# Rework of three phase seams in the mixture-of-experts decode kernel: placement of the per-layer-embedding products at the start of the expert rounds, the last down-projection load and row scatter, and the gate normalisation and final residual

A Trainium2 kernel in raw Bass, reviewed for correctness before it was run.

## The reference

~~~python
import jax, jax.numpy as jnp
from jax import lax
import numpy as np
D_MODEL = 1024
BATCH = 1
SEQ = 256
DEPTH = 1
DEC_BATCH = 8
DEC_SEQ = 8
PAST_LEN = 2048
PAGE_SIZE = 128
MIX_WIDTH = D_MODEL
POOL_WIDTH = MIX_WIDTH // 2
GMLP_WIDTH = MIX_WIDTH - POOL_WIDTH
POOL_WINDOWS = (2, 4, 8, 16)
N_POOL_GROUPS = len(POOL_WINDOWS)
POOL_GROUP = POOL_WIDTH // N_POOL_GROUPS
POOL_HIST = max(POOL_WINDOWS) - 1
CHUNK = 128
N_GMLP_HEADS = 4
GMLP_HEAD = GMLP_WIDTH // N_GMLP_HEADS
IN_WIDTH = POOL_WIDTH + 2 * GMLP_WIDTH
N_EXPERT_GROUPS = 4
EXPERTS_PER_GROUP = 8
N_EXPERTS = N_EXPERT_GROUPS * EXPERTS_PER_GROUP
TOP_K_INNER = 2
D_EXPERT = D_MODEL // 2
PLE_DIM = 256
EPS = 1e-6
kernel_name = 'hybrid_pool_gmlp_hmoe_decode_step'
def rmsnorm(x, g):
    xf = x.astype(jnp.float32)
    y = xf * lax.rsqrt(jnp.mean(xf * xf, axis=-1, keepdims=True) + EPS) * g.astype(jnp.float32)
    return y.astype(x.dtype)
def layernorm(x, g, b):
    xf = x.astype(jnp.float32)
    mu = jnp.mean(xf, axis=-1, keepdims=True)
    xc = xf - mu
    y = xc * lax.rsqrt(jnp.mean(xc * xc, axis=-1, keepdims=True) + EPS)
    return (y * g.astype(jnp.float32) + b.astype(jnp.float32)).astype(x.dtype)
def pool_mix(a, hist, pos0, w_pool, pool_scale):
    B, L, _ = a.shape
    ext = jnp.concatenate([hist.astype(jnp.float32), a.astype(jnp.float32)], axis=1)
    csum = jnp.concatenate([jnp.zeros((B, 1, POOL_WIDTH), jnp.float32),
                            jnp.cumsum(ext, axis=1)], axis=1)
    pos = pos0 + jnp.arange(L)
    cur = ext[:, POOL_HIST:]
    outs = []
    for gi, w in enumerate(POOL_WINDOWS):
        sl = slice(gi * POOL_GROUP, (gi + 1) * POOL_GROUP)
        win_sum = (csum[:, POOL_HIST + 1:POOL_HIST + 1 + L, sl]
                   - csum[:, POOL_HIST + 1 - w:POOL_HIST + 1 - w + L, sl])
        cnt = jnp.minimum(w, pos + 1).astype(jnp.float32)
        outs.append(win_sum / cnt[None, :, None] - cur[..., sl])
    pooled = jnp.stack(outs, axis=2)
    y = jnp.einsum('blgc,gcd->blgd', pooled, w_pool.astype(jnp.float32)).reshape(B, L, POOL_WIDTH)
    y = y * pool_scale.astype(jnp.float32)
    new_hist = ext[:, -POOL_HIST:]
    return y.astype(a.dtype), new_hist.astype(a.dtype)
def spatial_gate(u, v, w_spatial, b_spatial):
    B, L, _ = u.shape
    Lc = -(-L // CHUNK) * CHUNK
    nc = Lc // CHUNK
    vp = jnp.pad(v, ((0, 0), (0, Lc - L), (0, 0))).reshape(B, nc, CHUNK, N_GMLP_HEADS, GMLP_HEAD)
    mask = jnp.tril(jnp.ones((CHUNK, CHUNK), dtype=bool))
    w = jnp.where(mask[None], w_spatial, jnp.zeros_like(w_spatial))
    mixed = jnp.einsum('hts,bcshd->bcthd', w, vp) + jnp.transpose(b_spatial)[None, None, :, :, None]
    mixed = mixed.reshape(B, Lc, GMLP_WIDTH)[:, :L]
    return u * mixed
def hier_moe(x, w_rg, b_rg, w_re, b_re, w_eg, w_eu, w_ed):
    N = x.shape[0]
    g_logits = (x @ w_rg + b_rg).astype(jnp.float32)
    g_prob = jax.nn.softmax(g_logits, axis=-1)
    _, g_idx = lax.top_k(g_logits, 1)
    e_logits = (x @ w_re + b_re).astype(jnp.float32).reshape(N, N_EXPERT_GROUPS, EXPERTS_PER_GROUP)
    e_sel = jnp.take_along_axis(e_logits, g_idx[:, :, None], axis=1)[:, 0]
    e_val, e_idx = lax.top_k(e_sel, TOP_K_INNER)
    e_w = jax.nn.softmax(e_val, axis=-1) * jnp.take_along_axis(g_prob, g_idx, axis=1)
    flat = g_idx * EXPERTS_PER_GROUP + e_idx
    combine = jnp.sum(jax.nn.one_hot(flat, N_EXPERTS, dtype=jnp.float32) * e_w[..., None], axis=1)
    out = jnp.zeros((N, x.shape[1]), jnp.float32)
    for e in range(N_EXPERTS):
        h = jax.nn.silu(x @ w_eg[e]) * (x @ w_eu[e])
        out = out + combine[:, e:e + 1] * (h @ w_ed[e]).astype(jnp.float32)
    return out.astype(x.dtype)
def decoder_layer(x, p, hist, pos0, g_mix, w_in, w_pool, pool_scale, g_v, b_v, w_spatial,
                  b_spatial, w_out, g_ffn, w_rg, b_rg, w_re, b_re, w_eg, w_eu, w_ed,
                  w_ple, g_ple, w_ple_gate):
    B, L, D = x.shape
    xn = rmsnorm(x, g_mix)
    z = xn @ w_in
    a = z[..., :POOL_WIDTH]
    uv = jax.nn.gelu(z[..., POOL_WIDTH:])
    u = uv[..., :GMLP_WIDTH]
    v = layernorm(uv[..., GMLP_WIDTH:], g_v, b_v)
    pool_out, new_hist = pool_mix(a, hist, pos0, w_pool, pool_scale)
    gmlp_out = spatial_gate(u, v, w_spatial, b_spatial)
    h = x + jnp.concatenate([pool_out, gmlp_out.astype(pool_out.dtype)], axis=-1) @ w_out
    hn = rmsnorm(h, g_ffn).reshape(B * L, D)
    h = h + hier_moe(hn, w_rg, b_rg, w_re, b_re, w_eg, w_eu, w_ed).reshape(B, L, D)
    gate = jax.nn.sigmoid((rmsnorm(h, g_ple) @ w_ple_gate).astype(jnp.float32))
    h = h + ((p @ w_ple).astype(jnp.float32) * gate).astype(h.dtype)
    v_open = v[:, ((L - 1) // CHUNK) * CHUNK:]
    return h, new_hist, v_open
def setup_inputs(seed: int = 0) -> dict:
    key = jax.random.key(seed)
    ks = jax.random.split(key, 32)
    f = jnp.float32
    nrm = lambda k, shape, s: jax.random.normal(k, shape, f) * s
    gain = lambda k, shape: 1.0 + 0.05 * jax.random.normal(k, shape, f)
    return {
        'x_prompt': nrm(ks[0], (BATCH, SEQ, D_MODEL), 1.0),
        'x_sample': nrm(ks[1], (DEC_BATCH, DEC_SEQ, D_MODEL), 1.0),
        'state_pool': nrm(ks[2], (DEPTH, DEC_BATCH, POOL_HIST, POOL_WIDTH), 0.5),
        'p_prompt': nrm(ks[3], (DEPTH, BATCH, SEQ, PLE_DIM), 1.0),
        'p_sample': nrm(ks[4], (DEPTH, DEC_BATCH, DEC_SEQ, PLE_DIM), 1.0),
        'g_mix': gain(ks[5], (DEPTH, D_MODEL)),
        'w_in': nrm(ks[6], (DEPTH, D_MODEL, IN_WIDTH), D_MODEL ** -0.5),
        'w_pool': nrm(ks[7], (DEPTH, N_POOL_GROUPS, POOL_GROUP, POOL_GROUP), POOL_GROUP ** -0.5),
        'pool_scale': gain(ks[8], (DEPTH, POOL_WIDTH)),
        'g_v': gain(ks[9], (DEPTH, GMLP_WIDTH)),
        'b_v': nrm(ks[10], (DEPTH, GMLP_WIDTH), 0.02),
        'w_spatial': nrm(ks[11], (DEPTH, N_GMLP_HEADS, CHUNK, CHUNK), CHUNK ** -0.5),
        'b_spatial': gain(ks[12], (DEPTH, N_GMLP_HEADS, CHUNK)),
        'w_out': nrm(ks[13], (DEPTH, MIX_WIDTH, D_MODEL), MIX_WIDTH ** -0.5),
        'g_ffn': gain(ks[14], (DEPTH, D_MODEL)),
        'w_rg': nrm(ks[15], (DEPTH, D_MODEL, N_EXPERT_GROUPS), D_MODEL ** -0.5),
        'b_rg': nrm(ks[16], (DEPTH, N_EXPERT_GROUPS), 0.01),
        'w_re': nrm(ks[17], (DEPTH, D_MODEL, N_EXPERTS), D_MODEL ** -0.5),
        'b_re': nrm(ks[18], (DEPTH, N_EXPERTS), 0.01),
        'w_eg': nrm(ks[19], (DEPTH, N_EXPERTS, D_MODEL, D_EXPERT), D_MODEL ** -0.5),
        'w_eu': nrm(ks[20], (DEPTH, N_EXPERTS, D_MODEL, D_EXPERT), D_MODEL ** -0.5),
        'w_ed': nrm(ks[21], (DEPTH, N_EXPERTS, D_EXPERT, D_MODEL), D_EXPERT ** -0.5),
        'w_ple': nrm(ks[22], (DEPTH, PLE_DIM, D_MODEL), PLE_DIM ** -0.5),
        'g_ple': gain(ks[23], (DEPTH, D_MODEL)),
        'w_ple_gate': nrm(ks[24], (DEPTH, D_MODEL, D_MODEL), D_MODEL ** -0.5),
        'g_final': gain(ks[25], (D_MODEL,)),
    }
def reference(x_prompt, x_sample, state_pool, p_prompt, p_sample, g_mix, w_in, w_pool,
              pool_scale, g_v, b_v, w_spatial, b_spatial, w_out, g_ffn, w_rg, b_rg, w_re,
              b_re, w_eg, w_eu, w_ed, w_ple, g_ple, w_ple_gate, g_final):
    hp = x_prompt
    hs = x_sample
    zero_hist = jnp.zeros((x_prompt.shape[0], POOL_HIST, POOL_WIDTH), x_prompt.dtype)
    pool_p, pool_s, vchunk_s = [], [], []
    for i in range(DEPTH):
        lw = (g_mix[i], w_in[i], w_pool[i], pool_scale[i], g_v[i], b_v[i], w_spatial[i],
              b_spatial[i], w_out[i], g_ffn[i], w_rg[i], b_rg[i], w_re[i], b_re[i],
              w_eg[i], w_eu[i], w_ed[i], w_ple[i], g_ple[i], w_ple_gate[i])
        hp, hist_p, _ = decoder_layer(hp, p_prompt[i], zero_hist, 0, *lw)
        hs, hist_s, v_s = decoder_layer(hs, p_sample[i], state_pool[i], PAST_LEN, *lw)
        pool_p.append(hist_p)
        pool_s.append(hist_s)
        vchunk_s.append(v_s)
    y_prompt = rmsnorm(hp, g_final)
    y_sample = rmsnorm(hs, g_final)
    new_pool_prompt = jnp.stack(pool_p, axis=0)
    new_pool_sample = jnp.stack(pool_s, axis=0)
    new_vchunk_sample = jnp.stack(vchunk_s, axis=0)
    return (y_prompt, y_sample, new_pool_prompt, new_pool_sample, new_vchunk_sample)
_drawn_inputs = setup_inputs
def setup_inputs(seed=0):
    import zlib
    import numpy as np
    out = dict(_drawn_inputs(seed))
    spreads = {}
    factors = {'b_v': 2.726, 'b_rg': 4.766, 'b_re': 5.126, 'g_ple': 7.73}
    for name, (base, spread) in spreads.items():
        noise = np.random.default_rng([zlib.crc32(name.encode()), seed]).standard_normal(out[name].shape)
        drawn = base * np.exp(spread * noise) if base else spread * noise
        out[name] = __import__('jax').numpy.asarray(drawn.astype(out[name].dtype))
    for name, factor in factors.items():
        out[name] = (out[name] * factor).astype(out[name].dtype)
    return out
~~~

## The kernel before

This version passed the check below.

Parts that the change does not touch are left out, as marked.

~~~python
from contextlib import ExitStack
import numpy as np
import concourse.bass as bass
from concourse import mybir
from concourse.alu_op_type import AluOpType as ALU
ACT = mybir.ActivationFunctionType
AX = mybir.AxisListType
F32 = mybir.dt.float32
F32R = mybir.dt.float32r
BF16 = mybir.dt.bfloat16
I32 = mybir.dt.int32
U32 = mybir.dt.uint32
P = 128
D = 1024
KC = D // P
SEQ, DEC_B, DEC_L = 256, 8, 8
NS = DEC_B * DEC_L
NT = SEQ + NS
TILES = 3
ROWS = [P, P, NS]
W = 512
NG = 4
HIST = 15
EXT_S = SEQ + HIST
EXT_B = HIST + DEC_L
EXT = EXT_S + DEC_B * EXT_B
NE = 32
PLE = 256
EPS = 1e-6
BIG = 3.0e38
SLOTS = 48
PASSES = -(-NT // SLOTS)
HALF = 64
PAIRS = NE // 2
RING = 6
BLOCK = 512
MBLOCKS = 8
UBLOCKS = 4
SBLOCKS = 3
SPLIT = SBLOCKS * BLOCK
UNITS = 12
ROUNDS = PAIRS + 1
HI_RING, LO_RING = 4, 3
NOWHERE = 4096.0
EMPTY = 1024
def need(eng, sem, value):
    if not (isinstance(value, int) and value <= 0):
        eng.wait_ge(sem, value)
# ... lines 49 to 55 left out
def build(nc, x_prompt, x_sample, state_pool, p_prompt, p_sample, g_mix, w_in, w_pool, pool_scale,
# ... lines 57 to 60 left out
    with ctx:
        ctx.enter_context(nc.allow_non_contiguous_dma(reason="small transposed weights"))
        def sem(name):
            return ctx.enter_context(nc.semaphore(name))
        hn_rows = nc.dram_tensor("hn_rows", (NT, D), F32, kind="Internal").ap()
        moe_rows = nc.dram_tensor("moe_rows", (2 * NT, D), F32, kind="Internal").ap()
# ... lines 67 to 74 left out
        def sb(name, shape, dt=F32, stack=ctx):
            return stack.enter_context(nc.sbuf_tensor(name, shape, dt))
# ... lines 77 to 135 left out
        bss = rows[0:1, P + NG * P:P + NG * (P + NS)]
        b_rt = rows[0:1, P + NG * (P + NS):P + NG * (P + NS) + NG + NE]
        hp_out = perm[0:HIST, 0].rearrange("p a b -> p (a b)")[:, 0:W]
        a_new = perm[:, 0, NG:KC, 0:NS]
        hs_out = perm[0:NS, 1].rearrange("p a b -> p (a b)")[:, 0:W]
        junk = win[:, :, :, :].rearrange("p a g n -> p (a g n)")[:, 0:TILES * D].rearrange(
            "p (t d) -> p t d", t=TILES)
        zp = ext[:, :, HIST:EXT_S]
        zs = ext[:, :, EXT_S:EXT].rearrange("p g (b n) -> p g b n", b=DEC_B)
        win_flat = win[:, :, :, :].rearrange("p a g n -> p (a g n)")
        n_sel = TILES * SLOTS * NE // 2
        sel = win_flat[:, 0:n_sel].bitcast(BF16).rearrange("p (t s e) -> p t s e", t=TILES, s=SLOTS)
        at = n_sel + SLOTS * NE // 2
        sel_s = win_flat[:, n_sel:at].bitcast(BF16).rearrange("p (s e) -> p s e", s=SLOTS)
        place_b = win_flat[:, at:at + TILES * NE // 2].bitcast(BF16).rearrange("p (t e) -> p t e", t=TILES)
        at += TILES * NE // 2
        memb = win_flat[:, at:at + TILES * NE // 2].bitcast(BF16).rearrange("p (t e) -> p t e", t=TILES)
        at += TILES * NE // 2
        r_a, r_b = (win_flat[0:SLOTS, at + n * NE:at + (n + 1) * NE] for n in range(2))
# ... lines 155 to 171 left out
        tok_f = cols[:, 68:68 + 2 * TILES].rearrange("p (t c) -> p t c", t=TILES)
        ps = ctx.enter_context(nc.psum_tensor("ps", [P, 8, 512], F32))
        p_gu, p_t, p_y, p_x = ps[:, 0:2, :], ps[:, 2, :], ps[:, 3:5, :], ps[:, 5:7, :]
        IDX, FIRST_IDX, LOGITS, PLACES = 7, 4, 6, 5
        p_t = p_t[:, 0:2 * 4 * SLOTS].rearrange("p (g j s) -> p g j s", g=2, j=4)
        x_in = [sem(f"x_in{t}") for t in range(TILES)]
        g_row_in, p_in, small_in, row_in_s = sem("g_row_in"), sem("p_in"), sem("small_in"), sem("bias_in")
        setup_in, wpl_in = sem("setup_in"), sem("w_pool_in")
        gvb_in, bd_in = sem("gvb_in"), sem("bd_in")
        ple_in = sem("w_ple_in")
        raw_in = [sem(f"raw_in{s}") for s in range(RING)]
        ident_s, const_s, pool_c = sem("ident_ready"), sem("consts_ready"), sem("pool_chain")
        ws_masked, bd_ready = sem("ws_masked"), sem("bd_ready")
        vec_c, pass_c = sem("vector_chain"), sem("pass_chain")
        sq, ms, rt_s = sem("squares_summed"), sem("mean_squares"), sem("roots")
        normed, nT_s, nT_f = sem("rows_normed"), sem("normed_transposed"), sem("transposes_copied")
        pT_s, pT_f, ple_s, ple_f = sem("p_transposed"), sem("pT_copied"), sem("ple_done"), sem("ple_copied")
        ht_s, set_s, hist_f, wsp_f = sem("hist_in_transposed"), sem("setup_transposed"), sem("hist_copied"), sem("wsT_copied")
        a_s, a_f, v_s, v_f, u_s, u_f = (sem(n) for n in (
# ... lines 191 to 201 left out
        pads = sem("pads_zeroed")
        turns = sem("pool_turns")
        pass_done, scattered, experts_done = sem("pass_done"), sem("all_scattered"), sem("experts_done")
        hi_ready, lo_ready, unit_done = sem("hi_ready"), sem("lo_ready"), sem("unit_done")
        gu_copied, t_done, silu_done, h_step, hr_ready = (sem(n) for n in (
            "gate_up_copied", "gate_up_transposed", "silu_done", "hidden_step", "hidden_ready"))
        y_copied, y_added, y_scat = sem("y_copied"), sem("y_added"), sem("y_scattered")
        cur_in, cur_out, x_gath = sem("gather_rows_set"), sem("scatter_rows_set"), sem("x_gathered")
        x_done, xhi_done, xr_ready = sem("x_transposed"), sem("x_high"), sem("x_ready")
        moe_in = [sem(f"moe_in{t}") for t in range(TILES)]
        gate_in, gl_in = sem("gate_in"), sem("last_gains_in")
        h2_s, sq2, ms2, rt2, nrm2 = (sem(n) for n in (
            "moe_added", "squares2", "mean_squares2", "roots2", "rows_normed2"))
        tr2, cp2, gt_s, sig_s, h3_s, y_s, out_s = (sem(n) for n in (
            "transposed2", "copied2", "gate_done", "sigmoid_done", "h_final", "y_ready", "y_stored"))
        block = ctx.enter_context(nc.Block())
        def over_pass(eng, one_pass):
            one_pass(0)
            eng.wait_ge(most_r, 1)
            busiest = eng.value_load(most[0:1, 0:1], min_val=0, max_val=NT)
            with eng.If(busiest > SLOTS):
                with eng.Fori(1, PASSES) as q:
# ... lines 224 to 242 left out
        def _(sp):
# ... lines 244 to 248 left out
            for slot, part in enumerate((0, 2, 1)):
                sp.dma_start(ring[:, slot, :].rearrange("p (k n) -> p k n", k=KC),
                             w_in_v[:, :, part * W:(part + 1) * W]).then_inc(raw_in[slot], 16)
                if slot == 0:
                    for t, r in enumerate(ROWS):
# ... lines 254 to 256 left out
            for s in range(2):
                sp.dma_start(ring[:, 3 + s, :].rearrange("p (k n) -> p k n", k=4),
                             w_out_v[:, 4 * s:4 * s + 4, :]).then_inc(raw_in[3 + s], 16)
            sp.dma_start(w_ple_sb[:, :, :], w_ple[0].rearrange("(p k) n -> p k n", k=2)).then_inc(ple_in, 16)
            sp.wait_ge(normed, 3)
            sp.dma_start(g_row[:, :], g_ffn.partition_broadcast(P).rearrange(
                "q o d -> q (o d)")).then_inc(g_row_in, 16)
            expert_w = [w_eg[0].rearrange("e (p k) n -> e p (k n)", k=KC),
                        w_eu[0].rearrange("e (p k) n -> e p (k n)", k=KC),
                        w_ed[0].rearrange("e (p j) n -> e p (j n)", j=4)]
            def load_round(n, i, q, first, last):
                for slot in range(RING):
                    if has(2 * slot, first, last):
                        sp.wait_ge(wo_s, 3)
                        sp.wait_ge(unit_done, (n - 1) * UNITS + 2 * slot + 2)
                        kind, of_b = ((0, 0), (1, 0), (2, -1), (0, 1), (1, 1), (2, 0))[slot]
                        src = expert_w[kind][bass.ds(i * 2 + of_b, 1), :, :].rearrange("o p n -> (o p) n")
                        sp.dma_start(ring[:, slot, :], src).then_inc(raw_in[slot], 16)
            def store_mixer():
                sp.wait_ge(hst_f, 2)
                sp.dma_start(new_pool_prompt[0, 0], hp_out).then_inc(hst_out, 16)
                sp.dma_start(new_pool_sample[0].rearrange("b r c -> b r c")[:, HIST - DEC_L:HIST, :],
                             hs_out).then_inc(hst_out, 16)
                sp.dma_start(new_pool_sample[0, :, 0:HIST - DEC_L, :],
                             state_pool[0, :, DEC_L:HIST, :]).then_inc(hist_kept, 16)
                sp.wait_ge(v_n, 3)
                sp.dma_start(new_vchunk[0].rearrange("b l w -> (b l) w"), vt[0:NS, 2, :]).then_inc(v_out, 16)
            def store_hn():
                for t, r in enumerate(ROWS):
                    sp.wait_ge(normed, 3 + t + 1)
                    sp.dma_start(hn_rows[t * P:t * P + r, :],
                                 perm[0:r, t].rearrange("p k q -> p (k q)")).then_inc(hn_out, 16)
            def first_round(n, i, q, first, last):
                for slot, tenant, count, kind, e in ((0, a_s, NG, 0, 0), (1, v_s, TILES, 1, 0),
                                                     (5, pl_s, NG, 2, 0), (3, wo_s, TILES, 0, 1),
                                                     (4, wo_s, TILES, 1, 1)):
                    sp.wait_ge(tenant, count)
                    sp.dma_start(ring[:, slot, :], expert_w[kind][e]).then_inc(raw_in[slot], 16)
                    if slot == 1:
                        store_mixer()
# ... lines 297 to 305 left out
            for s in range(2):
                sp.wait_ge(unit_done, UNITS * (PAIRS - 1) + 2 * (3 + s) + 2)
                sp.dma_start(ring[:, 3 + s, :], w_gate_v[:, 4 * D * s:4 * D * (s + 1)]).then_inc(gate_in, 16)
            sp.wait_ge(unit_done, UNITS * PAIRS)
            for c, g in enumerate((g_ple, g_final.rearrange("(o d) -> o d", o=1))):
# ... lines 311 to 317 left out
            for t, r in enumerate(ROWS):
                sp.wait_ge(y_s, t + 1)
                sp.dma_start(y_rows[t], ple[0:r, t, :]).then_inc(out_s, 16)
            sp.wait_ge(out_s, 16 * TILES)
            sp.wait_ge(hst_out, 32)
# ... lines 323 to 325 left out
        def _(pool):
            link = chain(pool, pool_c)
            link(nc.gpsimd.memset(ident[:, :], 0.0))
            nc.gpsimd.affine_select(out=ident[:, :], in_=ident[:, :], compare_op=ALU.not_equal, fill=1.0,
                                    base=0, pattern=[[-1, P]], channel_multiplier=1).then_inc(ident_s, 1)
            link(nc.gpsimd.memset(bd_raw, 0.0))
            for b in range(DEC_B):
# ... lines 333 to 346 left out
            nc.gpsimd.memset(ones, 1.0).then_inc(const_s, 1)
            pool.wait_ge(wsp_f, 2)
            nc.gpsimd.affine_select(out=bd, in_=bd, compare_op=ALU.is_ge, fill=0.0, base=0,
                                    pattern=[[0, NG], [1, NS]], channel_multiplier=-1).then_inc(bd_ready, 1)
            pool.wait_ge(row_in_s, 48)
            nc.gpsimd.tensor_copy(
                bss.rearrange("p (h b l) -> p h b l", h=NG, b=DEC_B),
                bsp[:, :, 0:DEC_L].unsqueeze(2).to_broadcast([1, NG, DEC_B, DEC_L])).then_inc(bd_ready, 1)
            nc.gpsimd.affine_select(out=wsT[:, :, :], in_=wsT[:, :, :], compare_op=ALU.is_ge, fill=0.0,
                                    base=0, pattern=[[0, NG], [1, P]],
                                    channel_multiplier=-1).then_inc(ws_masked, 1)
            pool.wait_ge(pooled, NG + 1)
            pool.wait_ge(hst_s, 1)
            link(nc.gpsimd.memset(ones_b, 1.0))
            link(nc.gpsimd.iota(tok_f[:, :, 0], [[0, TILES]], base=0, channel_multiplier=1,
# ... lines 362 to 370 left out
            def gather(x, i):
                need(pool, x_done, x)
                pool.sem_inc(turns, 1)
                nc.gpsimd.tensor_copy(cur[:, 0:2], row_in[:, bass.ds(i * 2, 2)]).then_inc(cur_in, 1)
                pool.wait_ge(hn_out, 16 * TILES)
                pool.wait_ge(cur_in, x + 1)
                pool.sem_inc(turns, 1)
                for e in range(2):
                    nc.gpsimd.indirect_dma_start(
                        xg[e * SLOTS:(e + 1) * SLOTS, :], None, hn_rows,
                        bass.IndirectOffsetOnAxis(cur[:, e:e + 1].bitcast(U32), 0),
                        bounds_check=NT - 1, oob_is_err=False).then_inc(x_gath, 16)
            def scatter(x, i):
                pool.wait_ge(y_added, x + 1)
                need(pool, y_scat, x * 16)
                pool.sem_inc(turns, 1)
                nc.gpsimd.tensor_copy(cur[:, 2:3], row_out[:, bass.ds(i, 1)]).then_inc(cur_out, 1)
                pool.wait_ge(cur_out, x + 1)
                pool.sem_inc(turns, 1)
                nc.gpsimd.indirect_dma_start(
                    moe_rows, bass.IndirectOffsetOnAxis(cur[:, 2:3].bitcast(U32), 0), yo[:, :], None,
                    bounds_check=2 * NT - 1, oob_is_err=False).then_inc(y_scat, 16)
            def step(n, i, q, first, last):
                if not last:
                    gather(n + 1, i + 1)
                if not first:
                    for e in range(2):
                        scatter((q * PAIRS + i) * 2 - 2 + e, i * 2 - 2 + e)
# ... lines 399 to 403 left out
            def one_pass(q):
                if isinstance(q, int):
                    pool.wait_ge(normed, 6)
                slot_numbers()
                if isinstance(q, int):
                    pool.wait_ge(lg_s, 1)
                    zero(xr[:, :, :, :, SLOTS:HALF].bitcast(F32), xz[:, :, :, SLOTS:P],
                         h32[:, :, SLOTS:P], hr[:, :, :, SLOTS:HALF].bitcast(F32))
                pool.wait_ge(rows_r, 2 * q + 1)
                pool.sem_inc(turns, 1)
                gather(q * ROUNDS, 0)
                pool.wait_ge(rows_r, 2 * q + 2)
                pool.sem_inc(turns, 1)
                over_rounds(pool, q, step)
                pool.wait_ge(y_scat, (q + 1) * (16 * NE))
                pool.sem_inc(turns, 1)
                nc.gpsimd.memset(spare[:, 0:1], 0.0).then_inc(pass_done, 1)
                pool.wait_ge(pass_done, q + 1)
                pool.sem_inc(turns, 1)
            over_pass(pool, one_pass)
            nc.gpsimd.memset(spare[:, 0:1], 0.0).then_inc(scattered, 1)
        @block.tensor
        def _(pe):
# ... lines 427 to 441 left out
            pe.wait_ge(nT_f, 3)
            pe.wait_ge(raw_in[0], 16)
            for g in range(NG):
                for k in range(KC):
# ... lines 446 to 461 left out
            last.then_inc(set_s, 1)
            pe.wait_ge(raw_in[1], 16)
            pe.wait_ge(pT_f, 1)
            pe.wait_ge(hist_f, 1)
            for t, r in enumerate(ROWS):
# ... lines 467 to 469 left out
                last.then_inc(v_s, 1)
            pe.wait_ge(raw_in[2], 16)
            pe.wait_ge(wsp_f, 1)
            for g in range(NG):
# ... lines 474 to 509 left out
            for g in range(NG):
                mm(ps[:, 4 + g, 0:NT], wpl[:, g, :], mixT[:, g, :], start=True, stop=True).then_inc(pl_s, 1)
            pe.wait_ge(raw_in[3], 16)
            pe.wait_ge(raw_in[4], 16)
            pe.wait_ge(pl_f, NG)
            pe.wait_ge(sp_f, 2)
# ... lines 516 to 541 left out
            logits(0)
            turn_hn(2, NS)
            logits(1)
            logits(2)
            def ple_product(n):
                t, half = n // 2, n % 2
                if n == 0:
                    pe.wait_ge(ple_in, 16)
                    pe.wait_ge(nT_f, 6)
                need(pe, ple_f, n - 3)
                for k in range(2):
                    done = mm(ps[0:ROWS[t], n % 4, :], pT[:, k, t * P:t * P + ROWS[t]],
                              w_ple_sb[:, k, half * BLOCK:(half + 1) * BLOCK], start=k == 0, stop=k == 1)
                done.then_inc(ple_s, 1)
            ple_product(0)
            ple_product(1)
            pe.wait_ge(memb_s, 1)
            pe.wait_ge(const_s, 4)
            for t in range(TILES):
                for c in range(t + 1):
                    mm(ps[:, PLACES, t * NE:(t + 1) * NE], before if c == t else ones_b, memb[:, c, :],
# ... lines 563 to 568 left out
            def pick_slots(q):
                for n, (bank, experts_n) in enumerate(((FIRST_IDX, 2), (IDX, NE))):
                    pe.wait_ge(sel_r, 2 * q + n + 1)
                    for e in range(experts_n):
                        for t in range(TILES):
                            last = mm(ps[0:SLOTS, bank, 3 * e:3 * e + 3], sel[:, t, :, e], tok[:, t, :],
                                      start=t == 0, stop=t == TILES - 1)
                    last.then_inc(idx_s, 1)
                    if isinstance(q, int) and n == 0:
                        ple_product(3)
                        ple_product(4)
                    elif isinstance(q, int):
                        ple_product(5)
            def turn_x(x):
                pe.wait_ge(x_gath, (x + 1) * 32)
                for k in range(KC):
                    last = tr(p_x[:, k // 4, (k % 4) * P:(k % 4) * P + 2 * SLOTS],
                              xg[:, k * P:(k + 1) * P])
                last.then_inc(x_done, 1)
            def multiply(n, u, first, last):
                pe.wait_ge(lo_ready, n * UNITS + u + 1)
                slot, e, down = u // 2, u // 6, u % 6 >= 4
                for b in range(UBLOCKS):
# ... lines 592 to 600 left out
                    cut = slice(b * BLOCK, (b + 1) * BLOCK)
                    if b < SBLOCKS:
                        mm(out, parts, hi[:, u % HI_RING, cut], start=begin, stop=False)
                        done = mm(out, parts, lo[:, u % LO_RING, cut], start=False, stop=end)
                    else:
                        done = mm(out, z, ring[:, slot, blk * BLOCK:(blk + 1) * BLOCK],
                                  start=begin, stop=end)
                done.then_inc(unit_done, counted(u, first, last))
            def turn_hidden(x):
                pe.wait_ge(gu_copied, 2 * x + 2)
                need(pe, hr_ready, x)
                for c in range(2):
                    for j in range(4):
                        done = mm(p_t[:, c, j, :], gu[:, c, j, :], fold[:, :], start=True, stop=True)
                done.then_inc(t_done, 1)
            def step(n, i, q, first, last):
                x = (q * PAIRS + i) * 2
                if not last:
                    pe.wait_ge(xr_ready, q * PAIRS + i + 1)
                for u in range(UNITS):
                    if not has(u, first, last):
                        continue
                    if u == 4:
                        pe.wait_ge(hr_ready, x)
                        pe.wait_ge(y_added, x - 1)
                    if u == 10:
                        turn_x(n + 1)
                        pe.wait_ge(hr_ready, x + 1)
                        need(pe, y_added, x)
                    if not last and u == 6:
                        turn_hidden(x)
                    multiply(n, u, first, last)
                if not last:
                    turn_hidden(x + 1)
            def one_pass(q):
                pick_slots(q)
                pe.wait_ge(most_r, 1)
                turn_x(q * ROUNDS)
                pe.wait_ge(pads, 1)
                pe.wait_ge(ple_f, 6)
                over_rounds(pe, q, step)
            over_pass(pe, one_pass)
            for t, r in enumerate(ROWS):
                pe.wait_ge(nrm2, t + 1)
                if t:
                    pe.wait_ge(cp2, t)
                transposes(t, r, 6, r).then_inc(tr2, 1)
                pe.wait_ge(cp2, t + 1)
                if t == 0:
# ... lines 650 to 657 left out
        def _(act):
            acti = nc.scalar.activation
            def norm(t, r, col, s_sq, s_ms, s_rt, base):
                acti(junk[0:r, t, :], h[0:r, t, :], ACT.Square,
                     accum_out=stat[0:r, col, t:t + 1]).then_inc(s_sq, 1)
                act.wait_ge(s_ms, base + t + 1)
                acti(stat[0:r, col + 2, t:t + 1], stat[0:r, col + 1, t:t + 1], ACT.Sqrt).then_inc(s_rt, 1)
            act.wait_ge(vec_c, 1)
            for t, r in enumerate(ROWS):
# ... lines 667 to 677 left out
            act.wait_ge(set_s, 1)
            acti(wsT[:, :, :], ps[:, 3, :].rearrange("p (h t) -> p h t", h=NG), ACT.Copy).then_inc(wsp_f, 1)
            for t, r in enumerate(ROWS):
                act.wait_ge(v_s, t + 1)
                acti(vt[0:r, t, :], ps[0:r, t, :], ACT.Gelu_apprx_tanh).then_inc(v_f, 1)
            act.wait_ge(v_ms, 3)
            acti(stat[:, 6, :], stat[:, 5, :], ACT.Sqrt).then_inc(v_rt, 1)
            for g in range(NG):
                act.wait_ge(u_s, g + 1)
                if g == 0:
                    act.wait_ge(pT_s, 1)
                acti(mixT[:, NG + g, :], ps[:, 3 + g, 0:NT], ACT.Gelu_apprx_tanh).then_inc(u_f, 1)
            act.wait_ge(set_s, 2)
            acti(bd, ps[0:NS, 0, 0:NG * NS].rearrange("p (h t) -> p h t", h=NG), ACT.Copy).then_inc(wsp_f, 1)
            act.wait_ge(small_in, 48)
            for g in range(NG):
                act.wait_ge(pl_s, g + 1)
                acti(mixT[:, g, :], ps[:, 4 + g, 0:NT], ACT.Copy, scale=psc[:, g:g + 1]).then_inc(pl_f, 1)
            for t, r in enumerate(ROWS):
                act.wait_ge(h_s, t + 1)
                norm(t, r, 8, sq, ms, rt_s, 3)
            act.wait_ge(ex_in, 1)
            acti(grp_w[:, :, :], grp_x[:, :, :], ACT.Exp).then_inc(ge_s, 1)
            act.wait_ge(ex2_in, 1)
            acti(e_2[:, :, :], m_t[:, :, :], ACT.Exp).then_inc(e2_s, 1)
            def copy_ple(n):
                t, half = n // 2, n % 2
                act.wait_ge(ple_s, n + 1)
                acti(ple[0:ROWS[t], t, half * BLOCK:(half + 1) * BLOCK], ps[0:ROWS[t], n % 4, :],
                     ACT.Copy).then_inc(ple_f, 1)
            def high_x(n):
                act.wait_ge(x_done, n + 1)
                for e in range(2):
                    last = acti(xr[:, :, e, 0, 0:SLOTS],
                                p_x.rearrange("p b (k s) -> p (b k) s", s=P)[:, :, e * SLOTS:(e + 1) * SLOTS],
                                ACT.Copy)
                last.then_inc(xhi_done, 1)
            def copy_y(x, units):
                act.wait_ge(unit_done, units)
                need(act, y_added, x)
                acti(yc[:, :].rearrange("p (b n) -> p b n", b=2), p_y[HALF:HALF + SLOTS, :, :],
                     ACT.Copy).then_inc(y_copied, 1)
            def high_w(n, i, q, u, first, last):
                if u % 2 == 0:
                    act.wait_ge(raw_in[u // 2], (q * PAIRS + i) * 16 + (16 if u in (4, 10) else 32))
                wait_for_buffer(act, n, u, last, HI_RING)
                off = (u % 2) * UBLOCKS * BLOCK
                acti(hi[:, u % HI_RING, :], ring[:, u // 2, off:off + SPLIT],
                     ACT.Copy).then_inc(hi_ready, counted(u, first, last))
            def copy_gu(n, x, u):
                c = (u % 6) // 2
                act.wait_ge(unit_done, n * UNITS + u + 1)
                if c == 0:
                    need(act, t_done, x)
                acti(gu[:, c, :, :].rearrange("p j q -> p q j"),
                     p_gu[:, c, :].rearrange("p (q j) -> p q j", j=4), ACT.Copy).then_inc(gu_copied, 1)
            def silu(x):
                act.wait_ge(t_done, x + 1)
                need(act, hr_ready, x)
                acti(sg[:, :, :], p_t[:, 0], ACT.Silu).then_inc(silu_done, 1)
            def step(n, i, q, first, last):
                x = (q * PAIRS + i) * 2
                def high(*units):
                    for u in units:
                        high_w(n, i, q, u, first, last)
                if not first:
                    copy_gu(n - 1, x - 1, 9)
                if isinstance(n, int) and n == 0:
                    act.wait_ge(hn_out, 16 * TILES)
                    act.wait_ge(lg_s, 1)
                    for u in (0, 1, 2):
                        copy_ple(2 * u)
                        copy_ple(2 * u + 1)
                        high(u)
                    act.wait_ge(pads, 1)
                    high_x(n)
                elif not last:
                    high_x(n)
                    high(0, 1, 2)
                if not first:
                    copy_y(x - 2, (n - 1) * UNITS + 12)
                if not last:
                    high(3)
                if not first:
                    silu(x - 1)
                    high(4, 5)
# ... lines 764 to 773 left out
                    high(11)
                    copy_gu(n, x + 1, 7)
            def one_pass(q):
                over_rounds(act, q, step)
            over_pass(act, one_pass)
            for t, r in enumerate(ROWS):
                act.wait_ge(h2_s, 2 * t + 2)
                norm(t, r, 0, sq2, ms2, rt2, 0)
            for t, r in enumerate(ROWS):
                for half in range(2):
                    act.wait_ge(gt_s, 2 * t + half + 1)
                    acti(mixT[0:r, :, :].rearrange("p a b -> p (a b)")[:, half * BLOCK:(half + 1) * BLOCK]
                         if t != 1 else
                         win_flat[0:r, half * BLOCK:(half + 1) * BLOCK],
                         ps[0:r, 2 * t + half, :], ACT.Sigmoid).then_inc(sig_s, 1)
                act.wait_ge(h3_s, 2 * t + 2)
                acti(ext_flat[0:r, 0:D], h[0:r, t, :], ACT.Square,
                     accum_out=stat[0:r, 8, t:t + 1]).then_inc(sq2, 1)
                act.wait_ge(ms2, 3 + t + 1)
                acti(stat[0:r, 10, t:t + 1], stat[0:r, 9, t:t + 1], ACT.Sqrt).then_inc(rt2, 1)
        @block.vector
        def _(dve):
            V = nc.vector
            link = chain(dve, vec_c)
            def norm_rows(t, r, col, s_sq, s_ms, s_rt, base, gain, out, done):
                dve.wait_ge(s_sq, base + t + 1)
                V.tensor_scalar(stat[0:r, col + 1, t:t + 1], stat[0:r, col, t:t + 1], 1.0 / D, EPS,
                                ALU.mult, ALU.add).then_inc(s_ms, 1)
                dve.wait_ge(s_rt, base + t + 1)
                link(V.reciprocal(stat[0:r, col + 3, t:t + 1], stat[0:r, col + 2, t:t + 1]))
                src, g = h[0:r, t, :], gain[0:r]
                if out is None:
                    out = perm[0:r, t].rearrange("p k q -> p q k")
                    src = src.rearrange("p (q k) -> p q k", k=KC)
                    g = g.rearrange("p (q k) -> p q k", k=KC)
                V.scalar_tensor_tensor(out=out, in0=src, scalar=stat[0:r, col + 3, t:t + 1], in1=g,
                                       op0=ALU.mult, op1=ALU.mult).then_inc(done, 1)
            def copy_turned(t, m, bank):
                V.tensor_copy(nT[:, :, t * P:t * P + m],
# ... lines 813 to 864 left out
            for t, r in enumerate(ROWS):
                dve.wait_ge(v_f, t + 1)
                link(V.bn_stats(bst[0:r, t, :], vt[0:r, t, :]))
                link(V.bn_aggr(mv[0:r, t, :], bst[0:r, t, :]))
                V.tensor_scalar(stat[0:r, 5, t:t + 1], mv[0:r, t, 1:2], EPS, None, ALU.add).then_inc(v_ms, 1)
            dve.wait_ge(v_rt, 1)
            link(V.reciprocal(stat[:, 7, :], stat[:, 6, :]))
            dve.wait_ge(gvb_in, 32)
            for t, r in enumerate(ROWS):
                link(V.tensor_scalar(vt[0:r, t, :], vt[0:r, t, :], mv[0:r, t, 0:1], stat[0:r, 7, t:t + 1],
                                     ALU.subtract, ALU.mult))
                link(V.tensor_tensor(vt[0:r, t, :], vt[0:r, t, :], gv_row[0:r], ALU.mult))
                V.tensor_tensor(vt[0:r, t, :], vt[0:r, t, :], bv_row[0:r], ALU.add).then_inc(v_n, 1)
            dve.wait_ge(hst_s, 1)
            V.tensor_copy(hp_out, ps[0:HIST, 7, :]).then_inc(hst_f, 1)
            V.tensor_copy(hs_out, ps[0:NS, 2, :]).then_inc(hst_f, 1)
            V.tensor_scalar(stat[:, 15, :], stat[:, 15, :], 1.0, None, ALU.mult).then_inc(pooled, 1)
            dve.wait_ge(sp_s, 1)
            dve.wait_ge(u_f, NG)
            V.tensor_tensor(mixT[:, NG:KC, 0:SEQ], mixT[:, NG:KC, 0:SEQ],
                            ps[:, 0:2, :].rearrange("p b (g s) -> p (b g) s", g=2), ALU.mult).then_inc(sp_f, 1)
            V.tensor_tensor(mixT[:, NG:KC, SEQ:NT], mixT[:, NG:KC, SEQ:NT],
                            ps[:, 3, 0:NG * NS].rearrange("p (g s) -> p g s", g=NG), ALU.mult).then_inc(sp_f, 1)
            dve.wait_ge(hst_out, 32)
            dve.wait_ge(g_row_in, 32)
            for t, r in enumerate(ROWS):
                dve.wait_ge(wo_s, t + 1)
                V.tensor_tensor(h[0:r, t, :].rearrange("p (b n) -> p b n", b=2),
                                h[0:r, t, :].rearrange("p (b n) -> p b n", b=2),
                                ps[0:r, 2 * t:2 * t + 2, :], ALU.add).then_inc(h_s, 1)
                if t:
                    dve.wait_ge(nT_s, 3 + t)
# ... lines 897 to 949 left out
            def first_slots(q, step):
# ... lines 951 to 955 left out
                step(V.tensor_scalar(r_a[:, 0:2], out[:, :, 0], float(EMPTY), None, ALU.add))
                V.tensor_tensor(row_in[:, 0:2], r_a[:, 0:2], out[:, :, 1], ALU.add).then_inc(rows_r, 1)
                choose(NE)
            def all_slots(q, step):
# ... lines 960 to 966 left out
                V.scalar_tensor_tensor(out=row_out[:, 0:NE], in0=r_b, scalar=float(NT), in1=r_a,
                                       op0=ALU.mult, op1=ALU.add).then_inc(rows_r, 1)
            first_slots(0, link)
            link(V.tensor_reduce(m_1[:, 0, :], ps[:, PLACES, TILES * NE:(TILES + 1) * NE], AX.X, ALU.max))
# ... lines 971 to 988 left out
            def add_y(x):
                dve.wait_ge(y_copied, x + 1)
                need(dve, y_scat, x * 16)
                V.tensor_tensor(yo[:, :].rearrange("p (b n) -> p b n", b=2), p_y[0:SLOTS, :, :],
                                yc[:, :].rearrange("p (b n) -> p b n", b=2), ALU.add).then_inc(y_added, 1)
            def low_w(n, u, first, last):
                dve.wait_ge(hi_ready, n * UNITS + u + 1)
# ... lines 996 to 1000 left out
            def hidden(x, units):
                dve.wait_ge(silu_done, x + 1)
                need(dve, unit_done, units)
                V.tensor_tensor(h32[:, :, 0:SLOTS], sg[:, :, :], p_t[:, 1], ALU.mult).then_inc(h_step, 1)
                dve.wait_ge(h_step, x * 2 + 1)
                V.tensor_copy(hr[:, :, 0, 0:SLOTS], h32[:, :, 0:SLOTS]).then_inc(h_step, 1)
# ... lines 1007 to 1053 left out
            V.memset(spare[:, 1:2], 0.0).then_inc(experts_done, 1)
            dve.wait_ge(gl_in, 32)
            for t, r in enumerate(ROWS):
                dve.wait_ge(moe_in[t], 32)
                for c in range(2):
                    V.scalar_tensor_tensor(out=h[0:r, t, :], in0=ring[0:r, c, t * D:(t + 1) * D],
                                           scalar=cw[0:r, c, t:t + 1], in1=h[0:r, t, :], op0=ALU.mult,
                                           op1=ALU.add).then_inc(h2_s, 1)
                    dve.wait_ge(h2_s, 2 * t + c + 1)
                norm_rows(t, r, 0, sq2, ms2, rt2, 0, ring[:, 5, 0:D], None, nrm2)
                dve.wait_ge(tr2, t + 1)
                V.tensor_copy(nT[:, :, t * P:t * P + r],
                              ps[:, 6:8, :].rearrange("p b (k s) -> p (b k) s", s=P)[:, :, 0:r]).then_inc(cp2, 1)
            for t, r in enumerate(ROWS):
                sig = (mixT[0:r, :, :].rearrange("p a b -> p (a b)") if t != 1 else win_flat[0:r, :])[:, 0:D]
                dve.wait_ge(sig_s, 2 * t + 2)
                link(V.tensor_tensor(ple[0:r, t, :], ple[0:r, t, :], sig, ALU.mult))
                V.tensor_tensor(h[0:r, t, :], h[0:r, t, :], ple[0:r, t, :], ALU.add).then_inc(h3_s, 2)
                norm_rows(t, r, 8, sq2, ms2, rt2, 3, ring[:, 5, D:2 * D], ple[0:r, t, :], y_s)
_INS = ['x_prompt', 'x_sample', 'state_pool', 'p_prompt', 'p_sample', 'g_mix', 'w_in', 'w_pool',
        'pool_scale', 'g_v', 'b_v', 'w_spatial', 'b_spatial', 'w_out', 'g_ffn', 'w_rg', 'b_rg', 'w_re',
        'b_re', 'w_eg', 'w_eu', 'w_ed', 'w_ple', 'g_ple', 'w_ple_gate', 'g_final']
_OUTS = [(1, SEQ, D), (DEC_B, DEC_L, D), (1, 1, HIST, W), (1, DEC_B, HIST, W), (1, DEC_B, DEC_L, W)]
def kernel(**inputs):
    import concourse.bacc as bacc
    from concourse.bass_utils import run_bass_kernel_spmd
    nc = bacc.Bacc("TRN2", target_bir_lowering=False, num_devices=1)
    arrays, args = {}, []
    for name in _INS:
        a = np.ascontiguousarray(inputs[name])
        arrays[f"in_{name}_dram"] = a
        args.append(nc.dram_tensor(f"in_{name}_dram", a.shape, mybir.dt.from_np(a.dtype),
                                   kind="ExternalInput").ap())
    for i, shape in enumerate(_OUTS):
        args.append(nc.dram_tensor(f"out_{i}_dram", shape, F32, kind="ExternalOutput").ap())
# ... lines 1089 to 1092 left out
~~~

## The change

The change shortens the waits around the expert rounds. The embedding products move to PSUM banks that leave the gate/up banks free early, and the last product and its copy slip behind the first gathered rows. The last expert's down weights arrive as two halves with their own semaphores, and the scatter prepares its row index before its data is ready. At the tail, the gate matmul runs on rows carrying only the gain, the reciprocal root enters as the per-row scale of the sigmoid, and the final residual is pipelined by halves.

~~~diff
--- before.py
+++ after.py
@@ -141,8 +141,9 @@
         junk = win[:, :, :, :].rearrange("p a g n -> p (a g n)")[:, 0:TILES * D].rearrange(
             "p (t d) -> p t d", t=TILES)
         zp = ext[:, :, HIST:EXT_S]
         zs = ext[:, :, EXT_S:EXT].rearrange("p g (b n) -> p g b n", b=DEC_B)
+        ple_bank = (0, 1, 2, 3, 2, 3)
         win_flat = win[:, :, :, :].rearrange("p a g n -> p (a g n)")
         n_sel = TILES * SLOTS * NE // 2
         sel = win_flat[:, 0:n_sel].bitcast(BF16).rearrange("p (t s e) -> p t s e", t=TILES, s=SLOTS)
         at = n_sel + SLOTS * NE // 2
@@ -177,9 +178,9 @@
         x_in = [sem(f"x_in{t}") for t in range(TILES)]
         g_row_in, p_in, small_in, row_in_s = sem("g_row_in"), sem("p_in"), sem("small_in"), sem("bias_in")
         setup_in, wpl_in = sem("setup_in"), sem("w_pool_in")
         gvb_in, bd_in = sem("gvb_in"), sem("bd_in")
-        ple_in = sem("w_ple_in")
+        ple_in, last_in = sem("w_ple_in"), sem("last_half_in")
         raw_in = [sem(f"raw_in{s}") for s in range(RING)]
         ident_s, const_s, pool_c = sem("ident_ready"), sem("consts_ready"), sem("pool_chain")
         ws_masked, bd_ready = sem("ws_masked"), sem("bd_ready")
         vec_c, pass_c = sem("vector_chain"), sem("pass_chain")
@@ -207,12 +208,13 @@
             "gate_up_copied", "gate_up_transposed", "silu_done", "hidden_step", "hidden_ready"))
         y_copied, y_added, y_scat = sem("y_copied"), sem("y_added"), sem("y_scattered")
         cur_in, cur_out, x_gath = sem("gather_rows_set"), sem("scatter_rows_set"), sem("x_gathered")
         x_done, xhi_done, xr_ready = sem("x_transposed"), sem("x_high"), sem("x_ready")
+        scale2 = sem("gate_scale")
         moe_in = [sem(f"moe_in{t}") for t in range(TILES)]
         gate_in, gl_in = sem("gate_in"), sem("last_gains_in")
         h2_s, sq2, ms2, rt2, nrm2 = (sem(n) for n in (
-            "moe_added", "squares2", "mean_squares2", "roots2", "rows_normed2"))
+            "moe_added", "squares2", "mean_squares2", "roots2", "rows_gained"))
         tr2, cp2, gt_s, sig_s, h3_s, y_s, out_s = (sem(n) for n in (
             "transposed2", "copied2", "gate_done", "sigmoid_done", "h_final", "y_ready", "y_stored"))
         block = ctx.enter_context(nc.Block())
         def over_pass(eng, one_pass):
@@ -270,9 +272,14 @@
                         sp.wait_ge(wo_s, 3)
                         sp.wait_ge(unit_done, (n - 1) * UNITS + 2 * slot + 2)
                         kind, of_b = ((0, 0), (1, 0), (2, -1), (0, 1), (1, 1), (2, 0))[slot]
                         src = expert_w[kind][bass.ds(i * 2 + of_b, 1), :, :].rearrange("o p n -> (o p) n")
-                        sp.dma_start(ring[:, slot, :], src).then_inc(raw_in[slot], 16)
+                        if last:
+                            cut = UBLOCKS * BLOCK
+                            sp.dma_start(ring[:, slot, 0:cut], src[:, 0:cut]).then_inc(raw_in[slot], 16)
+                            sp.dma_start(ring[:, slot, cut:], src[:, cut:]).then_inc(last_in, 16)
+                        else:
+                            sp.dma_start(ring[:, slot, :], src).then_inc(raw_in[slot], 16)
             def store_mixer():
                 sp.wait_ge(hst_f, 2)
                 sp.dma_start(new_pool_prompt[0, 0], hp_out).then_inc(hst_out, 16)
                 sp.dma_start(new_pool_sample[0].rearrange("b r c -> b r c")[:, HIST - DEC_L:HIST, :],
@@ -380,13 +387,13 @@
                         xg[e * SLOTS:(e + 1) * SLOTS, :], None, hn_rows,
                         bass.IndirectOffsetOnAxis(cur[:, e:e + 1].bitcast(U32), 0),
                         bounds_check=NT - 1, oob_is_err=False).then_inc(x_gath, 16)
             def scatter(x, i):
-                pool.wait_ge(y_added, x + 1)
                 need(pool, y_scat, x * 16)
                 pool.sem_inc(turns, 1)
                 nc.gpsimd.tensor_copy(cur[:, 2:3], row_out[:, bass.ds(i, 1)]).then_inc(cur_out, 1)
                 pool.wait_ge(cur_out, x + 1)
+                pool.wait_ge(y_added, x + 1)
                 pool.sem_inc(turns, 1)
                 nc.gpsimd.indirect_dma_start(
                     moe_rows, bass.IndirectOffsetOnAxis(cur[:, 2:3].bitcast(U32), 0), yo[:, :], None,
                     bounds_check=2 * NT - 1, oob_is_err=False).then_inc(y_scat, 16)
@@ -547,11 +554,11 @@
                 t, half = n // 2, n % 2
                 if n == 0:
                     pe.wait_ge(ple_in, 16)
                     pe.wait_ge(nT_f, 6)
-                need(pe, ple_f, n - 3)
+                need(pe, ple_f, n - 1 if n > 3 else 0)
                 for k in range(2):
-                    done = mm(ps[0:ROWS[t], n % 4, :], pT[:, k, t * P:t * P + ROWS[t]],
+                    done = mm(ps[0:ROWS[t], ple_bank[n], :], pT[:, k, t * P:t * P + ROWS[t]],
                               w_ple_sb[:, k, half * BLOCK:(half + 1) * BLOCK], start=k == 0, stop=k == 1)
                 done.then_inc(ple_s, 1)
             ple_product(0)
             ple_product(1)
@@ -576,10 +583,8 @@
                     last.then_inc(idx_s, 1)
                     if isinstance(q, int) and n == 0:
                         ple_product(3)
                         ple_product(4)
-                    elif isinstance(q, int):
-                        ple_product(5)
             def turn_x(x):
                 pe.wait_ge(x_gath, (x + 1) * 32)
                 for k in range(KC):
                     last = tr(p_x[:, k // 4, (k % 4) * P:(k % 4) * P + 2 * SLOTS],
@@ -606,8 +611,10 @@
                         done = mm(out, z, ring[:, slot, blk * BLOCK:(blk + 1) * BLOCK],
                                   start=begin, stop=end)
                 done.then_inc(unit_done, counted(u, first, last))
             def turn_hidden(x):
+                if isinstance(x, int) and x == 0:
+                    pe.wait_ge(ple_f, 6)
                 pe.wait_ge(gu_copied, 2 * x + 2)
                 need(pe, hr_ready, x)
                 for c in range(2):
                     for j in range(4):
@@ -635,10 +642,11 @@
             def one_pass(q):
                 pick_slots(q)
                 pe.wait_ge(most_r, 1)
                 turn_x(q * ROUNDS)
+                if isinstance(q, int):
+                    ple_product(5)
                 pe.wait_ge(pads, 1)
-                pe.wait_ge(ple_f, 6)
                 over_rounds(pe, q, step)
             over_pass(pe, one_pass)
             for t, r in enumerate(ROWS):
                 pe.wait_ge(nrm2, t + 1)
@@ -702,9 +710,9 @@
             acti(e_2[:, :, :], m_t[:, :, :], ACT.Exp).then_inc(e2_s, 1)
             def copy_ple(n):
                 t, half = n // 2, n % 2
                 act.wait_ge(ple_s, n + 1)
-                acti(ple[0:ROWS[t], t, half * BLOCK:(half + 1) * BLOCK], ps[0:ROWS[t], n % 4, :],
+                acti(ple[0:ROWS[t], t, half * BLOCK:(half + 1) * BLOCK], ps[0:ROWS[t], ple_bank[n], :],
                      ACT.Copy).then_inc(ple_f, 1)
             def high_x(n):
                 act.wait_ge(x_done, n + 1)
                 for e in range(2):
@@ -719,8 +727,10 @@
                      ACT.Copy).then_inc(y_copied, 1)
             def high_w(n, i, q, u, first, last):
                 if u % 2 == 0:
                     act.wait_ge(raw_in[u // 2], (q * PAIRS + i) * 16 + (16 if u in (4, 10) else 32))
+                elif last:
+                    act.wait_ge(last_in, q * 16 + 16)
                 wait_for_buffer(act, n, u, last, HI_RING)
                 off = (u % 2) * UBLOCKS * BLOCK
                 acti(hi[:, u % HI_RING, :], ring[:, u // 2, off:off + SPLIT],
                      ACT.Copy).then_inc(hi_ready, counted(u, first, last))
@@ -744,14 +754,19 @@
                     copy_gu(n - 1, x - 1, 9)
                 if isinstance(n, int) and n == 0:
                     act.wait_ge(hn_out, 16 * TILES)
                     act.wait_ge(lg_s, 1)
-                    for u in (0, 1, 2):
-                        copy_ple(2 * u)
-                        copy_ple(2 * u + 1)
-                        high(u)
+                    copy_ple(0)
+                    copy_ple(1)
+                    high(0)
+                    copy_ple(2)
+                    copy_ple(3)
+                    high(1)
+                    copy_ple(4)
                     act.wait_ge(pads, 1)
                     high_x(n)
+                    copy_ple(5)
+                    high(2)
                 elif not last:
                     high_x(n)
                     high(0, 1, 2)
                 if not first:
@@ -779,14 +794,15 @@
             for t, r in enumerate(ROWS):
                 act.wait_ge(h2_s, 2 * t + 2)
                 norm(t, r, 0, sq2, ms2, rt2, 0)
             for t, r in enumerate(ROWS):
+                act.wait_ge(scale2, t + 1)
+                sig = (mixT[0:r, :, :].rearrange("p a b -> p (a b)") if t != 1 else win_flat[0:r, :])[:, 0:D]
                 for half in range(2):
                     act.wait_ge(gt_s, 2 * t + half + 1)
-                    acti(mixT[0:r, :, :].rearrange("p a b -> p (a b)")[:, half * BLOCK:(half + 1) * BLOCK]
-                         if t != 1 else
-                         win_flat[0:r, half * BLOCK:(half + 1) * BLOCK],
-                         ps[0:r, 2 * t + half, :], ACT.Sigmoid).then_inc(sig_s, 1)
+                    acti(sig[:, half * BLOCK:(half + 1) * BLOCK], ps[0:r, 2 * t + half, :], ACT.Sigmoid,
+                         scale=stat[0:r, 3, t:t + 1]).then_inc(sig_s, 1)
+                acti(stat[0:1, 13, t:t + 1], stat[0:1, 14, t:t + 1], ACT.Sqrt)
                 act.wait_ge(h3_s, 2 * t + 2)
                 acti(ext_flat[0:r, 0:D], h[0:r, t, :], ACT.Square,
                      accum_out=stat[0:r, 8, t:t + 1]).then_inc(sq2, 1)
                 act.wait_ge(ms2, 3 + t + 1)
@@ -794,12 +810,14 @@
         @block.vector
         def _(dve):
             V = nc.vector
             link = chain(dve, vec_c)
-            def norm_rows(t, r, col, s_sq, s_ms, s_rt, base, gain, out, done):
+            def mean_square(t, r, col, s_sq, s_ms, base):
                 dve.wait_ge(s_sq, base + t + 1)
                 V.tensor_scalar(stat[0:r, col + 1, t:t + 1], stat[0:r, col, t:t + 1], 1.0 / D, EPS,
                                 ALU.mult, ALU.add).then_inc(s_ms, 1)
+            def norm_rows(t, r, col, s_sq, s_ms, s_rt, base, gain, out, done):
+                mean_square(t, r, col, s_sq, s_ms, base)
                 dve.wait_ge(s_rt, base + t + 1)
                 link(V.reciprocal(stat[0:r, col + 3, t:t + 1], stat[0:r, col + 2, t:t + 1]))
                 src, g = h[0:r, t, :], gain[0:r]
                 if out is None:
@@ -1059,17 +1077,24 @@
                     V.scalar_tensor_tensor(out=h[0:r, t, :], in0=ring[0:r, c, t * D:(t + 1) * D],
                                            scalar=cw[0:r, c, t:t + 1], in1=h[0:r, t, :], op0=ALU.mult,
                                            op1=ALU.add).then_inc(h2_s, 1)
                     dve.wait_ge(h2_s, 2 * t + c + 1)
-                norm_rows(t, r, 0, sq2, ms2, rt2, 0, ring[:, 5, 0:D], None, nrm2)
+                V.tensor_tensor(perm[0:r, t].rearrange("p k q -> p q k"),
+                                h[0:r, t, :].rearrange("p (q k) -> p q k", k=KC),
+                                ring[0:r, 5, 0:D].rearrange("p (q k) -> p q k", k=KC), ALU.mult).then_inc(nrm2, 1)
+                mean_square(t, r, 0, sq2, ms2, 0)
+                dve.wait_ge(rt2, t + 1)
+                V.reciprocal(stat[0:r, 3, t:t + 1], stat[0:r, 2, t:t + 1]).then_inc(scale2, 1)
                 dve.wait_ge(tr2, t + 1)
                 V.tensor_copy(nT[:, :, t * P:t * P + r],
                               ps[:, 6:8, :].rearrange("p b (k s) -> p (b k) s", s=P)[:, :, 0:r]).then_inc(cp2, 1)
             for t, r in enumerate(ROWS):
                 sig = (mixT[0:r, :, :].rearrange("p a b -> p (a b)") if t != 1 else win_flat[0:r, :])[:, 0:D]
-                dve.wait_ge(sig_s, 2 * t + 2)
-                link(V.tensor_tensor(ple[0:r, t, :], ple[0:r, t, :], sig, ALU.mult))
-                V.tensor_tensor(h[0:r, t, :], h[0:r, t, :], ple[0:r, t, :], ALU.add).then_inc(h3_s, 2)
+                for half in range(2):
+                    cut = slice(half * BLOCK, (half + 1) * BLOCK)
+                    dve.wait_ge(sig_s, 2 * t + half + 1)
+                    link(V.tensor_tensor(ple[0:r, t, cut], ple[0:r, t, cut], sig[:, cut], ALU.mult))
+                    V.tensor_tensor(h[0:r, t, cut], h[0:r, t, cut], ple[0:r, t, cut], ALU.add).then_inc(h3_s, 1)
                 norm_rows(t, r, 8, sq2, ms2, rt2, 3, ring[:, 5, D:2 * D], ple[0:r, t, :], y_s)
 _INS = ['x_prompt', 'x_sample', 'state_pool', 'p_prompt', 'p_sample', 'g_mix', 'w_in', 'w_pool',
         'pool_scale', 'g_v', 'b_v', 'w_spatial', 'b_spatial', 'w_out', 'g_ffn', 'w_rg', 'b_rg', 'w_re',
         'b_re', 'w_eg', 'w_eu', 'w_ed', 'w_ple', 'g_ple', 'w_ple_gate', 'g_final']
~~~

## The check

The check is the build for the chip, then a run in the instruction-level simulator with its race detector on. The run must end, and the outputs must be finite and agree with the reference within bounds. The ways it can end:

A. it passes
B. a data race: two accesses to the same memory (SBUF, PSUM or DRAM) that nothing orders, a PSUM bank conflict among them
C. a semaphore race: a wait that different increments can meet, or an increment or clear that is not ordered with a wait and can change what the wait sees
D. deadlock or hang: instructions wait on each other for ever, whether the build finds the cycle, the simulator stops, or the run times out
E. NaN or inf turns up in an output or on the way
F. wrong values: finite, but they differ from the reference by more than the check allows
G. a read of memory that was never written or still holds another tile's data, or an access out of bounds
H. the build refuses the kernel: no space, an operand or instruction that the hardware rules do not allow, or a check of the builder such as low-precision accumulation
I. the chip stops the program with an error

## The review, before the run

**Embedding products in PSUM.** `ple_bank = (0, 1, 2, 3, 2, 3)`.
- Products 0 to 3 keep their old banks.
- Product 4 rewrites bank 2 and waits for `ple_f` 3, so copies 0 to 2 are done. Product 5 rewrites bank 3 and waits for 4, so copy 3 is done.
- Units 0 to 3 of round 0 write `p_gu` (banks 0 and 1). PE has already seen `ple_f` 4 through product 5, so copies 0 and 1 are finished.
- Bank 2 (`p_t`) is first written in `turn_hidden(0)`, which now waits for `ple_f` 6. Bank 3 (`p_y`) is first written at unit 10, later in PE order, because slot 2's units are absent in the first round.
- The guard `isinstance(x, int) and x == 0` needs integer `q` and `i` in the first step. The existing ACT test `isinstance(n, int) and n == 0` relies on the same thing.

**Deadlock around the reordering.**
- ACT runs copies 0 and 1, `high(0)`, copies 2 and 3, `high(1)`, copy 4, `high_x`, copy 5, `high(2)`.
- Product 4 needs copy 2, which needs `high(0)`. That needs only the slot 0 expert load, which depends on nothing later in PE.
- `high_x` needs `turn_x(0)`, which needs `most_r` and `x_gath` 32. The gather needs `rows_r` 1, signalled after the first index product, which stands before product 3 in PE's order.
- `high(2)` now sits behind `turn_x`. A cycle would require DVE to run `low_w(2)` before it raises `most_r`. The maximum over `PLACES` precedes even the definition of `low_w`, so this looks closed, although the increment itself is in omitted lines.

**Later read of `pT` and `w_ple_sb`.** Product 5 may now overlap `high_x` and the next gather.
- An alias with `xr` or `xz` would already have clashed with the unordered pad zeroing in the old version.
- An alias with `xg` would already have clashed with the first gather.
- `hi[2]` is still written after copy 5.

**Split last load.**
- Only slot 2 loads in the last round. `cut` is 4*512 = 2048, half of the 4096 columns.
- `raw_in[2]` still gains 16 per round. At i=16, q=0 the wait for unit 4 is 256+16 = 272, which is 16 from `w_in` plus 16 loads.
- Unit 5 waits for `last_in` at `q * 16 + 16`, and there is one increment of 16 per pass.
- Unit 4 touches columns 0:2048 and unit 5 the rest. DVE and PE inherit the order through `hi_ready` and `lo_ready`. Both DMAs follow the same `unit_done` wait.

**Scatter.**
- `cur[:, 2:3]` is rewritten after `need(pool, y_scat, x * 16)`, so the previous indirect DMA is finished.
- `row_out` is covered by the `rows_r` wait before the rounds.
- `y_added` is still awaited before the DMA reads `yo`.

**Gate.**
- sigmoid(((h·g)W)·r) equals the reference because r is one value per token and tokens are the output partitions. Relative precision is unchanged.
- `perm` is written after `h2_s` 2t+2. Its old readers are long finished: `moe_in` comes after the scatter, and ACT awaited `hn_out`.
- `stat[0:r, 3, t]` passes from DVE to ACT through `scale2`, which has three increments and waits of t+1.
- PE waits on `nrm2`, and the loop between `tr2` and `cp2` has no cycle.

**Final halves.**
- `sig_s` 2t+half+1 matches one increment per sigmoid.
- `h3_s` now rises by 1 per half, so ACT's wait for 2t+2 covers both.
- `link` orders the multiply before the add. The rewrite of `ple` in `norm_rows` follows `sq2`, which follows `h3_s`.
- ACT's reuse of `mixT` at t=2 follows `h3_s` 4.

**Dummy square root.** `stat[0:1, 14, t:t+1]` must hold a finite, non-negative value. Full-partition operations on columns 5 and 15 in the passing version read rows that no tile writes, and ACT begins with `act.wait_ge(vec_c, 1)`. Both suggest the whole of `stat` is set once at the start. Column 13 has no visible reader.

Least trust goes to the initial value of that unseen `stat` column, then to the unseen DVE order around `most_r`.

Chances: A 0.85, B 0.05, C 0.01, D 0.03, E 0.01, F 0.02, G 0.02, H 0.01, I 0.00.

Forecast: A

## The result

The version passed the check.

## Which parts matter

Each of these was run through the same check:

- the change without its part at lines 214 to 384 (from `"moe_added", "squares2", "mean_squares2", "roots2", "rows_normed2"))`) of the kernel before: deadlocked ("DeadlockException: Deadlock detected! / simulate(): machine quiescent with 21 timeline(s) still parked — deadlock: /   core 0 I-1453: parked on DeviceAcquire { device: Engine { engine: PE, component: WAIT_STAGE }, role: OTHER, parts: DeviceParts { mask: 65535, mode: 0 } }")
- the change without its part at lines 798 to 1071 (from `def norm_rows(t, r, col, s_sq, s_ms, s_rt, base, gain, out, done):`) of the kernel before: deadlocked ("DeadlockException: Deadlock detected! / simulate(): machine quiescent with 6 timeline(s) still parked — deadlock: /   core 0 I-2585: parked on SemWait { wait: SyncWait { sync_type: semaphore, id: 196, ant_name: Some("gate_scale"), wait_mode: sem_ge_imm, wait_value: Some(1), wait_reg: None }, receive_overhead_ns: 4 }")

## Why

The changed version passed. Two runs with a part left out test the two new semaphores. The PSUM bank order and the other places below are argued from the code.

**The split last load.** In the last round only slot 2 is loaded. SP now issues two DMAs for it: columns `0:cut` raise `raw_in[slot]`, and columns `cut:` raise `last_in`.
- Unit 4 on ACT waits for 16*16 + 16 = 272 on `raw_in[2]`: 16 from `w_in` plus sixteen loads. Unit 5 waits for `last_in` at `q * 16 + 16`, and one increment of 16 comes per pass.
- The first partial run dropped the lines from 214 to 384, the split load among them, and deadlocked. In code order, the holder is SP's last-round load, now a single DMA that raises only `raw_in[2]`. The waiter is ACT's unit 5, `act.wait_ge(last_in, q * 16 + 16)`.
- No instruction raises `last_in`, so ACT stays there. `hi_ready` for unit 5 never comes, DVE's `low_w` waits for it, and PE's `multiply` waits for `lo_ready`.
- The message names only a PE wait stage among 21 parked timelines. The `last_in` link is therefore read from the code.

**The gate scale.** DVE writes `stat[0:r, 3, t:t + 1]` and raises `scale2`. ACT waits for `t + 1` before it uses the column as the sigmoid's scale.
- The second partial run dropped lines 798 to 1071 and deadlocked. The message names `gate_scale` with wait value 1.
- In code order, DVE's gate loop is where the increment should stand, but it is back to `norm_rows`, which does not raise `scale2`. ACT then finishes its three `norm` calls and parks at `act.wait_ge(scale2, t + 1)` for t = 0. DVE goes on to wait for `sig_s`, which ACT would raise after that.
- The numbers hold because sigmoid(r·((h·g)W)) equals the reference gate. Tokens are the partitions of `ps[0:r, 2 * t + half, :]`, so r is one scale per partition.

**PSUM banks 2 and 3.** Product 4 rewrites bank 2 behind `ple_f` 3, and product 5 rewrites bank 3 behind 4. ACT copies in the order 0 to 5, so copies 2 and 3 are done by then.
- The old wait, `n - 3`, would give 1 for product 4. It could then overwrite product 2 before its copy (not run).
- Product 5's wait for 4 also covers copies 0 and 1, so units 0 to 3 may write banks 0 and 1.
- The first later write of bank 2 is in `turn_hidden(0)`, behind `pe.wait_ge(ple_f, 6)`. Every `gu_copied` increment shown also follows `copy_ple(5)` in ACT's order, so that wait is backed twice.

**No cycle at the start.** Product 4 needs copy 2, which stands after `high(0)` in ACT's order. The wait shown in `high(0)` is for slot 0's first expert load; the body of `wait_for_buffer` is not shown. `high_x` needs `turn_x`, and PE issues that before product 5. Copy 5 stands after `high_x`, in the same order.

**Final halves.** `h3_s` rises by 1 per half, so ACT's `2 * t + 2` still means both halves. Keeping the old increment of 2 would have satisfied that wait after the first half (not run).

**Scatter.** `y_added` is still awaited before the DMA that reads `yo`. The index copy and its `cur_out` wait moved ahead of it, behind `need(pool, y_scat, x * 16)`.

**Not settled.** No run isolates the bank change, the moved scatter wait or the dummy `ACT.Sqrt`. The lines that fill `stat[0:1, 14, :]` are not shown; the pass says only that the read was accepted. Whether the inputs took the extra passes is not shown either.

## On a chip

The pass does not show that the chip is any faster, nor how its real timing falls between PE writes and ACT reads in banks 2 and 3. The Trainium skill's PSUM page says that such a collision is not arbitrated and raises an error, so on a chip the embedding products and their copies rest on the `ple_s` and `ple_f` waits, whose increments the code attaches to the producing instructions.

## The review in hindsight

The forecast was right. The steps that the partial runs bear on were the counts for the two new semaphores: "there is one increment of 16 per pass" for `last_in`, and "three increments and waits of t+1" for `scale2`. Each partial run lacked the producer half of one pair and deadlocked. The message names `gate_scale` in the second; the link to `last_in` in the first is read from the code.

One step could have been firmer. For bank 2 the review rested on the guard in `turn_hidden` being emitted, which "needs integer `q` and `i` in the first step". The line after the guard, `pe.wait_ge(gu_copied, 2 * x + 2)`, already supplies an order. In the first step, every `copy_gu` call shown that runs comes after `copy_ple(5)` in ACT's stream.

The place given least trust, the contents of `stat` column 14, caused no failure. The review said that the line filling it was out of sight and kept a small chance on G.

## What to carry to other kernels

When a change adds a semaphore, list its increments and its waits side by side over every trip: in both partial runs, a wait left without its producer ended in deadlock. When one load is split in two, check that each consumer waits for the half it reads and that the old semaphore's total is unchanged. When PSUM banks are remapped, recompute every reuse wait from the new tenant order. The Trainium skill's PSUM page asks for a semaphore guard by bank or by bank and quadrant, not by address.
